# A change to a kernel

A Trainium2 kernel in raw Bass. Each change is traced through the code before it is run; then its result is given, and at the end why.

## The inputs

From the reference program:

~~~python
D_MODEL = 1024
BATCH = 1
SEQ = 512
DEPTH = 1
DEC_BATCH = 8
DEC_SEQ = 4
PAST_LEN = 2048
PAGE_SIZE = 128
HEAD_DIM = 64
N_SB_HEADS = 4
DIL_GROUPS = ((128, 1), (512, 4), (2048, 16))
N_DIL_GROUPS = 3
HEADS_PER_DIL_GROUP = 2
N_DIL_HEADS = N_DIL_GROUPS * HEADS_PER_DIL_GROUP
N_FOX_HEADS = 6
N_HEADS = N_SB_HEADS + N_DIL_HEADS + N_FOX_HEADS
N_KV_HEADS = N_SB_HEADS + N_FOX_HEADS
MIX_WIDTH = N_HEADS * HEAD_DIM
N_BRANCHES = 3
N_IN = 3 * MIX_WIDTH + N_FOX_HEADS + N_BRANCHES * D_MODEL
ATTN_SCALE = HEAD_DIM ** -0.5
ALIBI_MAX_EXP = 8.0
Q_BLOCK = 128
N_GROUPS = 4
EXPERTS_PER_GROUP = 4
N_EXPERTS = N_GROUPS * EXPERTS_PER_GROUP
TOP_K_FINE = 2
D_EXPERT = 256
N_MOD = 6
EPS = 1e-6
kernel_name = 'hybrid_sb_dilated_fox_hmoe_step'
~~~

The reference program's inputs, by name, type and shape:

~~~text
x_prompt: float32 [1, 512, 1024]
x_sample: float32 [8, 4, 1024]
cache_kv: float32 [160, 1, 128, 2, 10, 64]
cache_fox_logf: float32 [160, 1, 128, 6]
cache_dil1: float32 [8, 1, 128, 2, 2, 64]
cache_dil2: float32 [8, 1, 512, 2, 2, 64]
cache_dil3: float32 [8, 1, 2048, 2, 2, 64]
page_table: int32 [8, 16]
c_prompt: float32 [1, 1024]
c_sample: float32 [8, 1024]
norm1: float32 [1, 1024]
norm2: float32 [1, 1024]
w_mod: float32 [1, 1024, 6144]
b_mod: float32 [1, 6144]
w_in: float32 [1, 1024, 6150]
b_f: float32 [1, 6]
w_br_sb: float32 [1, 256, 1024]
w_br_dil: float32 [1, 128, 1024]
w_br_fox: float32 [1, 384, 1024]
w_o: float32 [1, 1024, 1024]
w_rg: float32 [1, 1024, 4]
b_rg: float32 [1, 4]
w_re: float32 [1, 1024, 16]
b_re: float32 [1, 16]
w1: float32 [1, 16, 1024, 256]
w3: float32 [1, 16, 1024, 256]
w2: float32 [1, 16, 256, 1024]
norm_f: float32 [1024]
~~~

## The kernel

This version passes the check below. Parts that the changes do not touch are left out, as marked.

~~~python
import numpy as np
import concourse.bass as bass
from concourse import mybir
from contextlib import ExitStack
F32 = mybir.dt.float32
I32 = mybir.dt.int32
ALU = mybir.AluOpType
ACT = mybir.ActivationFunctionType
AX = mybir.AxisListType.X
P = 128
D = 1024
KD = D // P
# ... lines 13 to 15 left out
TOK = SEQ + NB * NT
# ... lines 17 to 28 left out
DILATION = (1, 4, 16)
DIL_COLS = (256, 512, 512)
TOP = 2
CROWS = 64
OVER = 16
CHUNKS = NEXP + OVER
WSLOTS = 4
RING = 3
PAD_ROW = 4 * TOP * TOK
def const_table():
    parts, at = {}, 0
    r = np.arange(P)[:, None].astype(np.float64)
    c = np.arange(P)[None, :].astype(np.float64)
    tabs = {
        "ident": (r == c) * 1.0,
        "ones": np.ones((P, P)),
        "later_key": (r > c) * 1.0,
        "later_page": ((r > c) & (r // PAGES == c // PAGES)) * 1.0,
        "causal_add": np.where(c > r, NEG, 0.0),
        "strict_mul": (r < c) * 1.0,
    }
    for hh in range(2):
        for g in range(3):
            n = DIL_COLS[g]
            dist = r - (np.arange(n)[None, :] - (n - P))
            ok = (dist >= 0) & (dist % DILATION[g] == 0)
            if g == 0:
                ok &= dist <= 128
            tabs[f"dil{g}{hh}"] = np.where(ok, -SLOPES[g][hh] * dist, NEG)
    sd = np.zeros((P, 3, NT, 2))
    for g in range(3):
        for t in range(NT):
            for hh in range(2):
                dist = (128 + t - r[:, 0]) if g == 0 else DILATION[g] * (128 - r[:, 0])
                sd[:, g, t, hh] = np.where(dist <= 128 * DILATION[g], -SLOPES[g][hh] * dist, NEG)
    tabs["dil_past"] = sd.reshape(P, 24)
    nb = np.zeros((P, 64))
    sm = np.zeros((P, 16))
    for s in range(NT):
        for t in range(NT):
            for h in range(4):
                sm[s, 4 * h + t] = float(s < t)
            for h in range(NFOX):
                nb[s, 16 + 4 * h + t] = 0.0 if s <= t else NEG
            for g in range(3):
                for hh in range(2):
                    ok = (s <= t) if g == 0 else (s == t)
                    nb[s, 40 + 8 * g + 2 * t + hh] = -SLOPES[g][hh] * (t - s) if ok else NEG
    tabs["new_add"] = nb
    tabs["new_strict"] = sm
    sel = np.zeros((P, NFOX, P))
    for h in range(NFOX):
        sel[h, h] = 1.0
    tabs["pick_head"] = sel.reshape(P, NFOX * P)
    ids = np.zeros((P, 6 + P))
    ids[:, 0:5] = r + 128 * np.arange(5)
    ids[:, 5] = np.arange(P) // CROWS
    ids[:, 6:] = np.arange(P)
    tabs["moe_ids"] = ids
    tabs["fold"] = (np.arange(P)[:, None] % 32 == np.arange(32)[None, :]) * 1.0
    tabs["count4"] = np.tile(np.arange(4.0), (P, 5))
    for n, t in tabs.items():
        parts[n] = (at, at + t.shape[1])
        at += t.shape[1]
    return parts, np.concatenate([t for t in tabs.values()], axis=1).astype(np.float32)
SMALL = ("ident", "ones", "later_key", "later_page", "causal_add", "strict_mul", "dil_past", "new_add",
         "new_strict", "fold", "count4")
SERIES = {
    "forget_rows": ("lf_rowT", "lf_rowt", "lf_rows"),
    "past_steps": ("lf_tot", "lf_late", "lf_after", "lf_tr", "lf_past"),
    "own_keys": ("new_mm", "new_abs", "new_ln", "spn_ready", "new_a", "new_t", "new_exp", "new_ready",
                 "o_zero"),
    "routing": ("comb_ready", "rank_mm", "exp_id", "onehot_ready", "slots_mm", "slots_ready"),
    "rt_dve": ("rt_sub", "rt_d"),
    "rt_act": ("rt_exp", "rt_dexp"),
    "c_steps": ("c_e", "c_silu", "c_t", "cT_ready"),
    "f_steps": ("f_mm", "f_abs", "f_ln"),
    "xs_steps": ("xs_mm", "xs_part", "xs_fold"),
}
class Chain:
    def __init__(self, eng, sem):
        self.eng, self.sem, self.n, self.turn = eng, sem, 0, 0
    def __call__(self, ins):
        ins.then_inc(self.sem, 1)
        self.n += 1
        self.eng.wait_ge(self.sem, self.turn + self.n)
    def enter(self, i, per):
        self.turn, self.at, self.per = i * per, self.n, per
    def leave(self, turns):
        assert self.n - self.at == self.per, (self.n - self.at, self.per)
        self.turn, self.n = 0, self.at + turns * self.per
ARENA = 24128
def trunk_kernel(nc, I, O):
    parts, _ = const_table()
    ctx = ExitStack()
    with ctx:
        def sb(name, shape, dt=F32):
            return ctx.enter_context(nc.sbuf_tensor(name, shape, dt))
        sems = {}
        def sem(name):
            if name not in sems:
                sems[name] = ctx.enter_context(nc.semaphore(name))
            return sems[name]
        def done_at(name):
            for series, names in SERIES.items():
                if name in names:
                    return sem(series), names.index(name) + 1
        xT = sb("xT", [P, KD, TOK])
        hT = sb("hT", [P, KD, TOK])
        oT = sb("oT", [P, 6, TOK])
        modT = sb("modT", [P, 48, 9])
        vecT = sb("vecT", [P, 72])
        gainA = sb("gainA", [P, KD, 9])
        rstd = sb("rstd", [P, TOK])
        small = sb("small", [P, sum(parts[n][1] - parts[n][0] for n in SMALL)])
        wring = sb("wring", [P, 3, 4096])
        wr_sb = sb("wr_sb", [P, KD, 20])
        br_sb = sb("br_sb", [P, 20])
        qbd = sb("qbd", [P, NB, 64])
        wnew = sb("wnew", [NT, NB, 64])
        mnew = sb("mnew", [NT, NB, 32])
        spnew = sb("spnew", [NT, NB, 16])
        fox_past = sb("fox_past", [P, P, NFOX])
        ptab = sb("ptab", [1, P], I32)
        pidx = sb("pidx", [P, 1], I32)
        wf_sb = sb("wf_sb", [P, KD, NFOX])
        bf_sb = sb("bf_sb", [NFOX, 1])
        eps_sb = sb("eps_sb", [P, 1])
        ncn = sb("ncn", [NB * NT, NFOX])
        lfnew = sb("lfnew", [NT, NB, NFOX])
        arena = sb("arena", [P, ARENA])
        vs_d = nc.dram_tensor("v_sample_rows", [NB * NT, 1024], F32, kind="Internal").ap()
        h_d = nc.dram_tensor("expert_in_rows", [TOK, D], F32, kind="Internal").ap()
        y_d = nc.dram_tensor("expert_out_rows", [TOP * TOK, D], F32, kind="Internal").ap()
        gate_d = nc.dram_tensor("gate_tiles", [P, 24, TOK], F32, kind="Internal").ap()
        mod_d = nc.dram_tensor("mod_rows_late", [9, 4 * D], F32, kind="Internal").ap()
        nc_d = nc.dram_tensor("ncum_sample_rows", [NB * NT, NFOX], F32, kind="Internal").ap()
        cs = {}
        off = 0
        for n in SMALL:
            w = parts[n][1] - parts[n][0]
            cs[n] = small[:, off:off + w]
            off += w
        ident, ones, later_key, later_page = (cs[n] for n in ("ident", "ones", "later_key", "later_page"))
        def place(at, *shape):
            n = int(np.prod(shape))
            assert at + n <= ARENA, (at, shape)
            a = arena[:, at:at + n]
            if len(shape) == 2:
                a = a.rearrange("p (a b) -> p a b", b=shape[1])
            if len(shape) == 3:
# ... lines 180 to 254 left out
        gate_in = hT
# ... lines 256 to 262 left out
        flat_h = hT[:, :, :].rearrange("p a b -> p (a b)")
# ... lines 264 to 370 left out
        MODS = 4
# ... lines 372 to 386 left out
        def _(sp):
# ... lines 388 to 409 left out
            for c in range(MODS):
# ... lines 411 to 415 left out
            for t, (kind, c) in enumerate(MIXED):
                if t < 3:
                    sp.wait_ge(sem("w_used"), MODS - 2 + t)
# ... lines 419 to 421 left out
                chunk(MODS + t, (MODS + t) % 3, (wi if kind == "z" else wm)[:, 512 * c:512 * c + 512])
# ... lines 423 to 451 left out
            def shift_copy(g, b):
# ... lines 453 to 456 left out
                sp.dma_start(dst.rearrange("(s n) -> s n", s=16),
                             src.rearrange("(s n) -> s n", s=16)).then_inc(sem("shift"), 16)
# ... lines 459 to 606 left out
            sp.wait_ge(sem("shift"), 16 * 24)
# ... lines 608 to 644 left out
        def _(pool):
# ... lines 646 to 707 left out
            def settle():
                link(nc.gpsimd.tensor_tensor(carried[0:1, :], ones[0:1, 0:1], ones[0:1, 0:1], ALU.mult))
# ... lines 710 to 727 left out
                if c >= WSLOTS:
                    pool.wait_ge(sem("h_mm"), c - WSLOTS + 1)
                    pool.wait_ge(sem("y_mm"), c - WSLOTS + 1)
                    settle()
                for n, name in enumerate(("w1", "w3")):
                    pool.indirect_dma_start(
                        out=w13_at[slot][:, n, :], out_offset=None,
                        in_=I[name][0].rearrange("e (p k) f -> (e p) (k f)", p=P),
                        in_offset=bass.IndirectOffsetOnAxis(ap=w13_i[:, j:j + 1], axis=0),
                        bounds_check=NEXP * P - 1, oob_is_err=False).then_inc(sem(f"ld_e{slot}"), 16)
                for n in range(2):
                    pool.indirect_dma_start(
                        out=w2_at[slot][:, n, :], out_offset=None, in_=I["w2"][0].rearrange("e f d -> (e f) d"),
                        in_offset=bass.IndirectOffsetOnAxis(ap=w2_i[:, n, j:j + 1], axis=0),
                        bounds_check=NEXP * DE - 1, oob_is_err=False).then_inc(sem(f"ld_e{slot}"), 16)
            settle()
            gather(0)
            over_weights(1)
            for m in range(1, RING):
                gather(m)
            over_weights(3)
            for c in range(CHUNKS):
                scatter(c)
                if c % 2 == 0 and c // 2 + RING < CHUNKS // 2:
                    gather(c // 2 + RING)
                if c % 2 and c + WSLOTS < CHUNKS:
                    over_weights(c + WSLOTS)
        @block.tensor
        def _(pe):
            def mm(out, lhsT, rhs, start=True, stop=True, **k):
                return T.matmul(out, lhsT, rhs, start=start, stop=stop, **k)
            def mm_tokens(bank, lhsT, rhs, start, stop, rows=P):
                for s in range(2):
                    last = mm(psum[0:rows, bank + s, 0:HALF], lhsT, rhs[:, HALF * s:HALF * s + HALF], start, stop)
                return last
            pe.wait_ge(sem("ld_const"), 16 * 6)
            pe.wait_ge(sem("ld_c"), 16 * 6)
            pe.wait_ge(*done_at("c_silu"))
            for k in range(KD):
                T.transpose(banks[7][:, 9 * k:9 * k + 9], c_tmp[0:9, 128 * k:128 * k + 128], ident[0:9, 0:9])
            T.transpose(banks[7][:, 128:200], rows72[0:72, :], ident[0:72, 0:72]).then_inc(sem("c_steps"), 1)
            pe.wait_ge(sem("ld_x"), 32)
            for k in range(KD):
                if k >= 4:
                    pe.wait_ge(sem("x_evD" if k % 2 else "x_evA"), (k - 4) // 2 + 1)
                for i in range(4):
                    last = T.transpose(banks[k % 4][:, 128 * i:128 * i + 128], xin[:, i, 128 * k:128 * k + 128], ident)
                last.then_inc(sem("x_t"), 1)
            for k in range(KD):
                last = T.transpose(banks[4][:, 32 * k:32 * k + 32], xin[0:32, 4, 128 * k:128 * k + 128],
                                   ident[0:32, 0:32])
            last.then_inc(sem("x_t"), 1)
            def mod_chunk(u, bank):
                for r in range(2):
                    for q in range(4):
                        k = 2 * q + r
                        last = mm(banks[bank][32 * q:32 * q + 32, :], cT[:, k, :],
                                  wring[:, u, 512 * k:512 * k + 512], r == 0, r == 1, skip_group_check=True)
                last.then_inc(sem("w_used"), 1)
            def mod_fold(u, bank):
                mm(banks[bank][0:9, :], cs["fold"][:, 0:9], mod_rows[:, u, :]).then_inc(sem("mod_t"), 1)
            def mod_turn(u, bank):
                for j in range(4):
                    last = T.transpose(banks[bank][:, 128 * j:128 * j + 128], mod_rows[:, u, 128 * j:128 * j + 128], ident)
                last.then_inc(sem("mod_t"), 1)
            pe.wait_ge(*done_at("cT_ready"))
            pe.wait_ge(sem("x_evA"), 4)
            pe.wait_ge(sem("x_evD"), 4)
            for c in range(MODS):
                if c >= 3:
                    pe.wait_ge(sem("mod_ev"), c - 2)
                pe.wait_ge(sem(f"ld_w{c % 3}"), 16 * (c // 3 + 1))
                mod_chunk(c % 3, c % 3)
# ... lines 801 to 814 stand in the diff
            def fold_late():
                for c in folds:
                    pe.wait_ge(sem("mod_rows"), c + 1)
                    mod_fold(c % 3, 4 + c % 3)
                folds.clear()
            for t, (kind, c) in enumerate(MIXED):
                slot = (MODS + t) % 3
                pe.wait_ge(sem(f"ld_w{slot}"), 16 * ((MODS + t) // 3 + 1))
                if kind == "m":
                    pe.wait_ge(sem("mod_ev"), c - 2)
                    mod_chunk(slot, 4 + c % 3)
                    folds.append(c)
                    continue
                for j in range(4):
                    n = 4 * c + j
                    if n >= 2:
                        pe.wait_ge(sem("z_ev"), n - 1)
                    for k in range(KD):
                        w = wring[:, slot, 512 * k + 128 * j:512 * k + 128 * j + 128]
                        last = mm_tokens(2 * (n % 2), w, hT[:, k, :], k == 0, k == KD - 1)
                    last.then_inc(sem("z_mm"), 1)
                    if j == 0:
                        fold_late()
            fold_late()
            pe.wait_ge(sem("ld_f"), 32)
            pe.wait_ge(sem("mod_ev"), 12)
            for k in range(KD):
                last = mm_tokens(4, wf_sb[:, k, :], hT[:, k, :], k == 0, k == KD - 1, NFOX)
            last.then_inc(sem("f_steps"), 1)
            pe.wait_ge(*done_at("lf_tot"))
            mm(banks[7][:, 0:NFOX], later_page, lf_tot[:, 0, :]).then_inc(sem("past_steps"), 1)
            def gate_unit(u):
                t, half = u // 2, u % 2
                c = t // 2
                if u % 4 == 0:
                    slot, turn = gate_slot(c), (c - 1) // 3
                    pe.wait_ge(sem(f"ld_w{slot if c else 2}"), 16 * (7 + (turn + (slot == 2) if c else 0)))
                if u >= 4:
                    pe.wait_ge(sem("gate_ev"), u - 1)
                for k in range(KD):
                    last = mm(banks[gate_bank(u)][:, 0:HALF], gate_w[gate_slot(c)][:, k, 128 * (t % 2):128 * (t % 2) + 128],
                              hT[:, k, HALF * half:HALF * half + HALF], k == 0, k == KD - 1)
                last.then_inc(sem("gate_mm"), 1)
            pe.wait_ge(sem("z_ev"), 24)
            for u in FIRST:
                gate_unit(u)
            pe.wait_ge(*done_at("lf_after"))
            pe.wait_ge(sem("mod_ev"), 12)
            for h in range(NFOX):
                dst = banks[0][:, 128 * h:128 * h + 128] if h < 4 else banks[1][:, 128 * (h - 4):128 * (h - 3)]
                last = T.transpose(dst, lf_scan[:, h, :], ident)
            last.then_inc(sem("past_steps"), 1)
            pe.wait_ge(*done_at("lf_rowT"))
            for i in range(4):
                T.transpose(banks[6][:, 6 * i:6 * i + 6], logfT[0:6, 128 * i:128 * i + 128], ident[0:6, 0:6])
            T.transpose(banks[6][0:32, 24:30], logfT[0:6, SEQ:TOK], ident[0:6, 0:6])
            T.transpose(banks[6][0:32, 32:38], ncumT[0:6, SEQ:TOK], ident[0:6, 0:6]).then_inc(sem("forget_rows"), 1)
            pe.wait_ge(*done_at("lf_past"))
            for i in range(5):
                n = P if i < 4 else 32
                for g in range(4):
                    if i:
                        pe.wait_ge(sem("kt_ev" if g < 2 else "vt_ev"), 2 * (i - 1) + g % 2 + 1)
                    elif g >= 2:
                        pe.wait_ge(sem("gate_ev"), g - 1)
                    for j in range(4):
                        last = T.transpose(banks[g][0:n, 128 * j:128 * j + 128],
                                           zT[:, 8 + 4 * g + j, 128 * i:128 * i + n], ident)
                    last.then_inc(sem("kv_t"), 1)
            pe.wait_ge(sem("kt_ev"), 10)
            pe.wait_ge(sem("vt_ev"), 10)
            pe.wait_ge(*done_at("lf_rows"))
# ... lines 887 to 894 left out
            for h in range(4):
# ... lines 896 to 902 left out
                for n, kt in enumerate((3, 2, 1, 0)):
# ... lines 904 to 907 left out
                    for k2 in range(kt + 1, 4):
                        last = mm(bk[:, 128 * k2:SEQ], ones, sb_sp[h % 2][:, k2, 128 * k2:SEQ], False, k2 == 3)
# ... lines 910 to 1051 left out
            def column_max_back(i, b0):
                pe.wait_ge(sem("dg_ready"), i * 2 + (b0 + 1))
                mm(banks[6][:, 128:160], ones[0:32, :], s_dg[0:32, b0 % 2, :]).then_inc(sem("m_b"), 1)
            def sticks(i, b0):
# ... lines 1056 to 1059 left out
                mm(a, ones, s_y[:, 16:272], False, False)
                mm(a.rearrange("p (a b) -> p a b", b=16), ones[0:NT, :],
                   s_sn[0:NT, b0 % 2, :].unsqueeze(1).to_broadcast([NT, PAGES, 16]), False, True).then_inc(sem("a_mm"), 1)
            def sums(i, b0):
                pe.wait_ge(sem("r_ready"), i * 2 + (b0 + 1))
                mm(banks[6][:, 160:192], ones, s_r[:, b0 % 2, :], True, False)
                mm(banks[6][:, 160:192], ones[0:NT, :], s_rn[0:NT, b0 % 2, :], False, True).then_inc(sem("l_mm"), 1)
# ... lines 1067 to 1140 left out
            for n in range(GATES):
# ... lines 1142 to 1145 left out
                for k in kts:
                    last = mm_tokens(2 * (n % 4), wbr[:, k, 128 * m:128 * m + 128], oT[:, k, :], k == kts[0], k == kts[-1])
# ... lines 1148 to 1217 left out
            rb = r_b.rearrange("p i e -> p (i e)")
            mm(banks[1][:, 0:80], cs["strict_mul"], rb)
            last = mm(banks[1][:, 80:160], ones, rb)
            last.then_inc(sem("routing"), 1)
            pe.wait_ge(*done_at("onehot_ready"))
            for n in range(10):
                r = rows_of(n // TOP)
                last = mm(banks[7][:, 0:3 * CHUNKS], slot_oh[0:r, n, :], pay_c[0:r, n, :], n == 0, n == 9)
            last.then_inc(sem("routing"), 1)
            def turn_rows(c):
                m = c // 2
                pe.wait_ge(sem(f"ld_g{m % RING}"), 16 * (m // RING + 1))
                if c >= 2:
                    pe.wait_ge(sem("xg_ev"), c - 1)
                r = slice(CROWS * (c % 2), CROWS * (c % 2) + CROWS)
                for k in range(KD):
                    last = T.transpose(banks[c % 2][:, CROWS * k:CROWS * k + CROWS],
                                       xrow[r, m % RING, 128 * k:128 * k + 128], ident[r, r])
                last.then_inc(sem("xg_t"), 1)
            def hidden(c):
                slot = c % WSLOTS
                pe.wait_ge(sem("xg_ev"), c + 1)
                pe.wait_ge(sem(f"ld_e{slot}"), (64 if c % 2 else 48) * (c // WSLOTS + 1))
                if c >= 2:
                    pe.wait_ge(sem("hid_ready"), c - 1)
                for k in range(KD):
                    for side in range(2):
                        f0 = DE * k + P * side
                        last = mm(banks[2 + c % 2][CROWS * side:CROWS * side + CROWS, 0:256],
                                  xg[:, c % RING, CROWS * k:CROWS * k + CROWS], w13_at[slot][:, :, f0:f0 + P],
                                  k == 0, k == KD - 1, skip_group_check=True)
                last.then_inc(sem("h_mm"), 1)
            def turn_hidden(c):
                pe.wait_ge(sem("hid_ready"), c + 1)
                if c:
                    pe.wait_ge(sem("hidT_ev"), c)
                T.transpose(banks[4][:, 0:P], hidr[:, c % RING, :], ident).then_inc(sem("hid_t"), 1)
            def outputs(c):
                pe.wait_ge(sem("hidT_ev"), c + 1)
                if c >= 2:
                    pe.wait_ge(sem("yc_ev"), c - 1)
                for k in range(2):
                    for side in range(2):
                        last = mm(banks[5 + c % 2][CROWS * side:CROWS * side + CROWS, :],
                                  hidT[:, c % RING, CROWS * k:CROWS * k + CROWS],
                                  w2_at[c % WSLOTS][:, k, 512 * side:512 * side + 512],
                                  k == 0, k == 1, skip_group_check=True)
                last.then_inc(sem("y_mm"), 1)
            turn_rows(0)
            turn_rows(1)
            for c in range(CHUNKS):
                hidden(c)
                if c:
                    outputs(c - 1)
                if c + 2 < CHUNKS:
                    turn_rows(c + 2)
                turn_hidden(c)
            outputs(CHUNKS - 1)
        @block.scalar
        def _(act):
            link = Chain(act, sem("act_own"))
            def f(out, in_, fn, **k):
                return A.activation(out, in_, fn, **k)
            A.preload_act_table_set("natural_log_exp_and_others")
            act.wait_ge(sem("ld_c"), 16 * 6)
            f(c_tmp[0:9, :], c_raw[0:9, :], ACT.Exp, scale=-1.0).then_inc(sem("c_steps"), 1)
            for k in range(0, KD, 2):
                act.wait_ge(sem("x_t"), k + 1)
                A.copy(xT[:, k, 0:SEQ], banks[k % 4]).then_inc(sem("x_evA"), 1)
            def squares(updated=None):
                for k in range(KD):
                    if updated:
                        act.wait_ge(updated, k + 1)
                    f(hT[:, k, :], xT[:, k, :], ACT.Square).then_inc(sem("sq"), 1)
            def gain_and_shift(n, shift):
                for k in range(KD):
                    act.wait_ge(sem("x_normed"), KD * n + k + 1)
                    last = f(hT[:, k, 0:SEQ], hT[:, k, 0:SEQ], ACT.Identity, scale=gainA[:, k, 0:1],
                             bias=modT[:, shift + k, 0:1])
                last.then_inc(sem("h_ready"), 1)
            def norm_root(n):
                act.wait_ge(sem("ss"), n + 1)
                link(f(as_halves(rstd[:, :]), halves(5), ACT.Ln, scale=1.0 / D, bias=eps_sb[:, 0:1]))
                f(rstd[:, :], rstd[:, :], ACT.Exp, scale=-0.5).then_inc(sem("rs"), 1)
            act.wait_ge(sem("x_evD"), 4)
            act.wait_ge(sem("x_evD"), 5)
# ... lines 1304 to 1314 stand in the diff
                    act.wait_ge(sem("w_used"), c + 1)
                    act.wait_ge(sem("mod_t"), c - 2)
                    A.copy(mod_rows[:, c % 3, :], banks[4 + c % 3]).then_inc(sem("mod_rows"), 1)
                    continue
                for n in range(4 * c, 4 * c + 4):
                    act.wait_ge(sem("z_mm"), n + 1)
                    A.copy(as_halves(zT[:, n, :]), halves(2 * (n % 2))).then_inc(sem("z_ev"), 1)
            act.wait_ge(*done_at("f_abs"))
            link(f(fscr[0:NFOX, 2, :], fscr[0:NFOX, 1, :], ACT.Exp))
            f(fscr[0:NFOX, 3, :], fscr[0:NFOX, 2, :], ACT.Ln, bias=1.0).then_inc(sem("f_steps"), 1)
            def gate_out(u):
                t, half = u // 2, u % 2
                n = t // STAGE
                act.wait_ge(sem("gate_mm"), u + 1)
                if n >= 2 and u % (2 * STAGE) == 0:
                    act.wait_ge(sem(f"st_g{n % 2}"), 16 * (n // 2))
                A.copy(gate_st[:, t % (2 * STAGE), HALF * half:HALF * half + HALF], banks[gate_bank(u)][:, 0:HALF]
                       ).then_inc(sem("gate_ev"), 1)
            for u in FIRST:
                gate_out(u)
            for i in range(5):
                n = P if i < 4 else 32
                for g in range(2):
                    act.wait_ge(sem("kv_t"), 4 * i + g + 1)
                    A.copy(ktok[i][0:n, 512 * g:512 * g + 512], banks[g][0:n, :]).then_inc(sem("kt_ev"), 1)
            def stick_logs(h):
                tmp = sb_tmp[h % 2]
                for kt in range(4):
                    c = slice(128 * kt, SEQ)
                    act.wait_ge(sem("sb_abs"), 4 * h + kt + 1)
                    link(f(tmp[:, kt, c], tmp[:, kt, c], ACT.Exp))
                    f(tmp[:, kt, c], tmp[:, kt, c], ACT.Ln, bias=1.0).then_inc(sem("sb_ln"), 1)
            stick_logs(0)
            for h in range(4):
                if h < 3:
                    stick_logs(h + 1)
                for u in STICK[h]:
                    gate_out(u)
                for n, kt in enumerate((3, 2, 1, 0)):
                    zm = sb_zm[h % 2][:, kt, 128 * kt:SEQ]
                    act.wait_ge(sem("sba_read"), 4 * h + n + 1)
                    f(zm, zm, ACT.Exp).then_inc(sem("sb_exp"), 1)
                act.wait_ge(sem("sbo_mm"), h + 1)
                o = 64 * (h % 2)
                A.copy(oT[o:o + 64, h // 2, 0:SEQ], banks[6][o:o + 64, :]).then_inc(sem("sbo_ev"), 1)
            for h in range(NFOX):
                act.wait_ge(sem("nck_mm"), h + 1)
                A.copy(nck[h], banks[2 + h]).then_inc(sem("nck_ev"), 1)
            def weights(n):
                act.wait_ge(sem("mx_ready"), n + 1)
                s = sc_sb[:, n % 3, 0:units[n]["cols"]]
                f(s, s, ACT.Exp, bias=rowst[:, 1, n % 3:n % 3 + 1],
                  accum_out=rowst[:, 2, n % 3:n % 3 + 1]).then_inc(sem("ex"), 1)
            def own_logs():
                act.wait_ge(*done_at("new_abs"))
                link(f(own_ln[0:NT, :, :], own_ln[0:NT, :, :], ACT.Exp))
                f(own_ln[0:NT, :, :], own_ln[0:NT, :, :], ACT.Ln, bias=1.0).then_inc(sem("own_keys"), 1)
            def own_weights():
                act.wait_ge(*done_at("new_t"))
                f(wnew[:, :, 0:16], wnew[:, :, 0:16], ACT.Exp).then_inc(sem("own_keys"), 1)
            weights(0)
            weights(1)
            for n, u in enumerate(units):
                if n == 1:
                    own_logs()
                if n == 5:
                    own_weights()
                if n + 2 < NU:
                    weights(n + 2)
                gate_out(FILL[n][0])
                for tg in range(u["tg0"], u["tg1"]):
                    if tg % 2:
                        group_out(act, n, tg, A.copy, "tg_evA")
# ... lines 1388 to 1466 left out
            for n in range(1, 5):
                h2_stats(n)
                h2_turned(n - 1)
            h2_turned(4)
            act.wait_ge(*done_at("rt_sub"))
            f(r_ge, r_ge, ACT.Exp).then_inc(sem("rt_act"), 1)
            act.wait_ge(*done_at("rt_d"))
            f(r_w2, r_w2, ACT.Exp).then_inc(sem("rt_act"), 1)
            def features_out(c):
                act.wait_ge(sem("xg_t"), c + 1)
                if c >= RING:
                    act.wait_ge(sem("h_mm"), c - RING + 1)
                A.copy(xg[:, c % RING, :], banks[c % 2]).then_inc(sem("xg_ev"), 1)
            def gate_half(c):
                act.wait_ge(sem("h_mm"), c + 1)
                if c >= RING:
                    act.wait_ge(sem("hid_ready"), c - RING + 1)
                f(sil[:, c % RING, :], banks[2 + c % 2][:, 0:P], ACT.Silu).then_inc(sem("sil_ready"), 1)
            def hidden_out(c):
                act.wait_ge(sem("hid_t"), c + 1)
                if c >= RING:
                    act.wait_ge(sem("y_mm"), c - RING + 1)
                A.copy(hidT[:, c % RING, :], banks[4][:, 0:P]).then_inc(sem("hidT_ev"), 1)
            features_out(0)
            features_out(1)
            for c in range(CHUNKS):
                gate_half(c)
                if c + 2 < CHUNKS:
                    features_out(c + 2)
                hidden_out(c)
            A.preload_act_table_set("natural_log_exp_and_others")
            for n in range(5):
                act.wait_ge(sem("xo_ev"), n + 6)
                row_stats(n, 5)
        @block.vector
        def _(dve):
            link = Chain(dve, sem("dve_own"))
            def tt(out, a, b, op):
                return V.tensor_tensor(out, a, b, op)
            def ts(out, a, s1, s2, op0, op1=None):
                if op1 is None:
                    return V.tensor_scalar(out, a, s1, None, op0)
                return V.tensor_scalar(out, a, s1, s2, op0, op1)
            def stt(out, a, s, b, op0, op1):
                return V.scalar_tensor_tensor(out=out, in0=a, scalar=s, in1=b, op0=op0, op1=op1)
            V.memset(eps_sb[:, :], EPS)
            V.memset(cT, 0.0)
            V.memset(lf_one, 1.0)
            link(V.memset(qbd[:, :, :], 0.0))
            dve.wait_ge(*done_at("c_e"))
            link(ts(c_tmp[0:9, :], c_tmp[0:9, :], 1.0, None, ALU.add))
            link(V.reciprocal(c_tmp[0:9, :], c_tmp[0:9, :]))
            tt(c_tmp[0:9, :], c_tmp[0:9, :], c_raw[0:9, :], ALU.mult).then_inc(sem("c_steps"), 1)
            dve.wait_ge(*done_at("c_t"))
            V.tensor_copy(vecT[:, :], banks[7][:, 128:200])
            V.tensor_copy(cT[:, :, 0:9], banks[7][:, 0:72].rearrange("p (k n) -> p k n", n=9)).then_inc(sem("c_steps"), 1)
            dve.wait_ge(*done_at("cT_ready"))
            for k in range(1, KD, 2):
                dve.wait_ge(sem("x_t"), k + 1)
                V.tensor_copy(xT[:, k, 0:SEQ], banks[k % 4]).then_inc(sem("x_evD"), 1)
            dve.wait_ge(sem("x_t"), KD + 1)
            V.tensor_copy(xT[:, :, SEQ:TOK], banks[4][:, 0:256].rearrange("p (k n) -> p k n", n=32)
                          ).then_inc(sem("x_evD"), 1)
            dve.wait_ge(sem("ld_lf"), 16)
            for h in range(NFOX):
                last = V.tensor_tensor_scan(lf_scan[:, h, :], lf_one, lf_page[:, :, h], 0.0, ALU.mult, ALU.add)
            link(last)
            V.tensor_copy(lf_tot[:, 0, :], lf_scan[:, :, P - 1]).then_inc(sem("past_steps"), 1)
            dve.wait_ge(*done_at("lf_tot"))
            def mod_out(bank, j):
                parts4 = banks[bank].rearrange("p (j q n) -> p j n q", q=4, n=32)[:, :, 0:9, :]
                link(V.tensor_reduce(modT[:, j, :], parts4, AX, ALU.add))
                bm = vecT[:, j].unsqueeze(2).to_broadcast([P, 4, 9])
                return tt(modT[:, j, :], modT[:, j, :], bm, ALU.add)
            def gain(n, shift, norm):
                bn = vecT[:, norm:norm + 8].unsqueeze(2).to_broadcast([P, KD, 9])
                link(stt(gainA[:, :, :], modT[:, shift + 8:shift + 16, :], 1.0, bn, ALU.add, ALU.mult))
            def normed(n):
# ... lines 1545 to 1560 stand in the diff
            gain(0, 0, 48)
            modulate(0, 0)
            for c in range(MODS, 12):
                dve.wait_ge(sem("mod_t"), c + 1)
                dve.wait_ge(sem("ld_bm"), 64 * (c // 4))
                mod_sum(4 + c % 3, c % 4).then_inc(sem("mod_ev"), 1)
            dve.wait_ge(*done_at("f_mm"))
            dve.wait_ge(sem("ld_f"), 32)
            y, ya, yl = fscr[0:NFOX, 0, :], fscr[0:NFOX, 1, :], fscr[0:NFOX, 3, :]
            dve.wait_ge(sem("st_modrows"), 128)
            link(ts(as_halves(y), halves(4, NFOX), bf_sb[:, 0:1], None, ALU.add))
            stt(ya, y, -1.0, y, ALU.mult, ALU.min).then_inc(sem("f_steps"), 1)
            dve.wait_ge(*done_at("f_ln"))
            link(stt(logfT[0:NFOX, :], y, 0.0, yl, ALU.min, ALU.subtract))
            link(V.memset(ya, 1.0))
            V.tensor_tensor_scan(ncumT[0:NFOX, 0:SEQ], ya[:, 0:SEQ], logfT[0:NFOX, 0:SEQ], 0.0, ALU.mult, ALU.subtract)
            lfs = logfT[0:NFOX, SEQ:TOK].rearrange("p (b t) -> p b t", t=NT)
            ncs = ncumT[0:NFOX, SEQ:TOK].rearrange("p (b t) -> p b t", t=NT)
            last = link(ts(ncs[:, :, 0], lfs[:, :, 0], -1.0, None, ALU.mult))
            for t in range(1, NT):
                last = tt(ncs[:, :, t], ncs[:, :, t - 1], lfs[:, :, t], ALU.subtract)
                if t < NT - 1:
                    link(last)
            last.then_inc(sem("forget_rows"), 1)
            dve.wait_ge(*done_at("lf_rowT"))
            dve.wait_ge(*done_at("lf_late"))
            link(tt(lf_tot[:, 1, :], lf_tot[:, 0, :], banks[7][:, 0:NFOX], ALU.add))
            for h in range(NFOX):
                last = ts(lf_scan[:, h, :], lf_scan[:, h, :], -1.0, lf_tot[:, 1, h:h + 1], ALU.mult, ALU.add)
            last.then_inc(sem("past_steps"), 1)
            dve.wait_ge(*done_at("lf_tr"))
            V.tensor_copy(fox_past[:, :, 0:4].rearrange("p a h -> p h a"),
                          banks[0].rearrange("p (h a) -> p h a", h=4))
            V.tensor_copy(fox_past[:, :, 4:6].rearrange("p a h -> p h a"),
                          banks[1][:, 0:256].rearrange("p (h a) -> p h a", h=2)).then_inc(sem("past_steps"), 1)
            dve.wait_ge(*done_at("lf_rowt"))
            V.tensor_copy(lf_tok[:, 0:4, :], banks[6][:, 0:24].rearrange("p (i h) -> p i h", h=6))
            V.tensor_copy(lf_tok[0:32, 4, :], banks[6][0:32, 24:30])
            V.tensor_copy(ncn[:, :], banks[6][0:32, 32:38]).then_inc(sem("forget_rows"), 1)
            dve.wait_ge(sem("z_ev"), 24)
            for j, tile in enumerate(PAIR_TILES):
                for hh in range(2):
                    r = slice(64 * hh, 64 * hh + 64)
                    V.tensor_copy(qbd[r, :, 8 * j + 4 * hh:8 * j + 4 * hh + 4],
                                  zT[r, tile, SEQ:TOK].rearrange("p (b t) -> p b t", t=NT))
            for g in range(3):
                for hh in range(2):
                    r = slice(64 * hh, 64 * hh + 64)
                    last = V.tensor_copy(qbd[r, :, 40 + 8 * g + hh:48 + 8 * g:2],
                                         zT[r, 2 + g, SEQ:TOK].rearrange("p (b t) -> p b t", t=NT))
            last.then_inc(sem("qbd_ready"), 1)
            for i in range(5):
                n = P if i < 4 else 32
                for g in range(2):
                    dve.wait_ge(sem("kv_t"), 4 * i + g + 3)
                    V.tensor_copy(vtok[0:n, i, 512 * g:512 * g + 512], banks[2 + g][0:n, :]
                                  ).then_inc(sem("vt_ev"), 1)
            def stick_scores(h):
                zm, tmp = sb_zm[h % 2], sb_tmp[h % 2]
                if h >= 2:
                    dve.wait_ge(sem("sbo_mm"), h - 1)
                for kt in range(4):
                    c = slice(128 * kt, SEQ)
                    dve.wait_ge(sem("sbz_mm"), 4 * h + kt + 1)
                    ts(zm[:, kt, c], banks[kt][:, c], SCALE, None, ALU.mult).then_inc(sem("sbz_read"), 1)
                    dve.wait_ge(sem("sbz_read"), 4 * h + kt + 1)
                    stt(tmp[:, kt, c], zm[:, kt, c], -1.0, zm[:, kt, c], ALU.mult, ALU.min
                        ).then_inc(sem("sb_abs"), 1)
            stick_scores(0)
            for h in range(4):
                if h < 3:
                    stick_scores(h + 1)
                spl, zm, tmp = sb_sp[h % 2], sb_zm[h % 2], sb_tmp[h % 2]
                for kt in range(4):
                    c, dg = slice(128 * kt, SEQ), slice(128 * kt, 128 * kt + 128)
                    dve.wait_ge(sem("sb_ln"), 4 * h + kt + 1)
                    link(stt(spl[:, kt, c], zm[:, kt, c], 0.0, tmp[:, kt, c], ALU.max, ALU.add))
# ... lines 1638 to 1658 left out
            def logits(n):
# ... lines 1660 to 1663 left out
                for s, (tile, k0, cols, at) in enumerate(u["subs"]):
# ... lines 1665 to 1672 left out
                    stt(sc[:, at:at + cols], banks[c % 2][:, 0:cols], SCALE, bias, ALU.mult, ALU.add
# ... lines 1674 to 1681 left out
            def own_logits():
# ... lines 1683 to 1687 left out
                stt(own_ln[0:NT, :, :], wnew[:, :, 0:16], -1.0, wnew[:, :, 0:16], ALU.mult, ALU.min
                    ).then_inc(sem("own_keys"), 1)
                link(stt(wnew[:, :, 16:64], nv[:, :, 16:64], SCALE,
# ... lines 1691 to 1695 left out
            def own_softplus():
                dve.wait_ge(*done_at("new_ln"))
                link(stt(spnew[:, :, :], wnew[:, :, 0:16], 0.0, own_ln[0:NT, :, :], ALU.max, ALU.add))
# ... lines 1699 to 1730 left out
            def read_scores(i, b0, n):
# ... lines 1732 to 1742 left out
                else:
                    bias = cs["dil_past"]
                    last = stt(s_dl[:, par, 0:8], banks[5][:, 0:8], SCALE, bias[:, 0:8], ALU.mult, ALU.add)
                    for g in (1, 2):
                        for hh in range(2):
                            a = 32 * g + hh
                            c = slice(8 * g + hh, 8 * g + 8, 2)
                            last = stt(s_dl[:, par, c], banks[5][:, a:a + 391:130], SCALE, bias[:, c],
                                       ALU.mult, ALU.add)
                last.then_inc(sem("s_read"), 1)
            def start_softmax(i, b0):
# ... lines 1754 to 1756 left out
                stt(s_y[:, 0:256], z, -1.0, z, ALU.mult, ALU.min).then_inc(sem("z_abs"), 1)
# ... lines 1758 to 1766 left out
            def softplus(i, b0):
                z = s_w[:, b0 % 2, 0:256]
                dve.wait_ge(sem("z_ln"), i * 2 + (b0 + 1))
                link(stt(s_sp[:, 0:256], z, 0.0, s_y[:, 0:256], ALU.max, ALU.add))
# ... lines 1771 to 1881 left out
            for i in (0, 4):
                r = rows_of(i)
                last = stt(mod_row(2, i), mod_row(2, i), 1.0, rowtmp_n2[0:r, :], ALU.add, ALU.mult)
# ... lines 1885 to 1897 left out
            def normed_rows(n):
# ... lines 1899 to 1905 left out
                link(stt(h, x1(i), rs_col[0:r, i:i + 1], mod_row(2, i), ALU.mult, ALU.mult))
# ... lines 1907 to 1936 left out
            def first_max(val, mx, oh):
                link(V.tensor_reduce(mx, val, AX, ALU.max))
                link(tt(r_t, val, wide(mx), ALU.is_ge))
                link(stt(r_t, r_t, -100.0, count4, ALU.mult, ALU.add))
# ... lines 1941 to 1949 left out
            link(stt(r_es, r_oh1, NEG, r_es, ALU.mult, ALU.add))
# ... lines 1951 to 1963 left out
            link(stt(r_gg, r_w2, 1.0, r_gg, ALU.add, ALU.mult))
# ... lines 1965 to 1975 left out
            link(stt(r_over, row_ids[:, 1:9].unsqueeze(1).to_broadcast([P, NEXP, 8]), float(CROWS),
                     r_tot[:, 5, :].unsqueeze(2).to_broadcast([P, NEXP, 8]), ALU.mult, ALU.is_lt))
            link(V.tensor_reduce(r_n, r_over, AX, ALU.add))
            link(V.tensor_tensor_scan(r_end, ones[:, 0:NEXP], r_n, 0.0, ALU.mult, ALU.add))
# ... lines 1980 to 1997 left out
            link(stt(r_s, r_q, -float(CROWS), r_s, ALU.mult, ALU.add))
# ... lines 1999 to 2002 left out
            link(stt(r_ch, r_ch, 2.0, r_p1, ALU.mult, ALU.subtract))
            link(stt(r_ch, r_q, 1.0, r_ch, ALU.is_lt, ALU.mult))
# ... lines 2005 to 2021 left out
            def gated(c):
                dve.wait_ge(sem("sil_ready"), c + 1)
                stt(hidr[:, c % RING, :], banks[2 + c % 2][:, P:2 * P], gate_t[:, c:c + 1], sil[:, c % RING, :],
# ... lines 2025 to 2035 left out
            def last_rows(i):
                n = rows_of(i)
                dve.wait_ge(sem("rs"), i + 7)
                stt(orow[0:n, i, :], x1(i), rs_col[0:n, 5 + i:6 + i], normf_rows[0:n, :], ALU.mult, ALU.mult
# ... lines 2040 to 2071 left out
~~~

## The check

Each version is built for the chip and then run in the instruction-level simulator with its race detector on. The run must end, and the outputs must be finite and agree with the reference within bounds. A version can fail by a data race, a semaphore race, a deadlock, NaN or inf, wrong values, a read of memory that it has not written, or a refusal by the build. The simulator fills memory that was never written with NaN and refuses most reads of bytes that still belong to an earlier tile.

## Change 1, to the kernel above

~~~diff
--- before.py
+++ after.py
@@ -801,14 +801,13 @@
                 if c:
                     pe.wait_ge(sem("mod_rows"), c)
                     mod_turn((c - 1) % 3, (c - 1) % 3)
+                for k in ((0, 1, 2), (3, 4, 5), (6, 7), ())[c]:
+                    pe.wait_ge(sem("sq"), k + 1)
+                    last = mm_tokens(5, ones, hT[:, k, :], k == 0, k == KD - 1)
+                    if k == KD - 1:
+                        last.then_inc(sem("ss"), 1)
             pe.wait_ge(sem("mod_rows"), MODS)
             mod_turn((MODS - 1) % 3, (MODS - 1) % 3)
-            def norm_sums(n):
-                for k in range(KD):
-                    pe.wait_ge(sem("sq"), KD * n + k + 1)
-                    last = mm_tokens(5, ones, hT[:, k, :], k == 0, k == KD - 1)
-                last.then_inc(sem("ss"), 1)
-            norm_sums(0)
             pe.wait_ge(sem("h_ready"), 2)
             pe.wait_ge(sem("mod_ev"), MODS)
             folds = []
@@ -1304,11 +1303,12 @@
             act.wait_ge(sem("x_evA"), 4)
             squares()
             for c in range(MODS):
+                if c == MODS - 1:
+                    norm_root(0)
                 act.wait_ge(sem("w_used"), c + 1)
                 if c >= 3:
                     act.wait_ge(sem("mod_t"), c - 2)
                 A.copy(mod_rows[:, c % 3, :], banks[c % 3]).then_inc(sem("mod_rows"), 1)
-            norm_root(0)
             gain_and_shift(0, 0)
             for kind, c in MIXED:
                 if kind == "m":
@@ -1545,16 +1545,17 @@
                 dve.wait_ge(sem("rs"), n + 1)
                 for k in range(KD):
                     tt(hT[:, k, :], xT[:, k, :], rstd[:, :], ALU.mult).then_inc(sem("x_normed"), 1)
+            def modulate(n, shift):
                 dve.wait_ge(sem("x_normed"), KD * (n + 1))
-            def modulate(n, shift):
-                normed(n)
                 hs = hT[:, :, SEQ:TOK].rearrange("p k (b t) -> p k b t", t=NT)
                 link(tt(hs, hs, gainA[:, :, 1:9].unsqueeze(3).to_broadcast([P, KD, NB, NT]), ALU.mult))
                 tt(hs, hs, modT[:, shift:shift + 8, 1:9].unsqueeze(3).to_broadcast([P, KD, NB, NT]), ALU.add
                    ).then_inc(sem("h_ready"), 1)
             def mod_sum(bank, u):
                 return tt(bm_rows[0:9, u, :], banks[bank][0:9, :], bm_rows[0:9, u, :], ALU.add)
-            for c in range(4):
+            for c in range(MODS):
+                if c == MODS - 1:
+                    normed(0)
                 dve.wait_ge(sem("mod_t"), c + 1)
                 mod_out(c % 3, slice(4 * c, 4 * c + 4)).then_inc(sem("mod_ev"), 1)
             dve.wait_ge(sem("mod_ev"), 4)
~~~

### Trace

1. The hunks.
- Hunk 1 (TensorE): `norm_sums` and its call after the last `mod_turn` go. The same `sq` waits and `mm_tokens(5, ones, hT[:, k, :], ...)` move into the `MODS` loop, k = 0,1,2 at c=0, k = 3,4,5 at c=1, k = 6,7 at c=2, none at c=3; `ss` rises at k=7. Touches banks 5 and 6, `hT`, `sq`, `ss`.
- Hunk 2 (ScalarE): `norm_root(0)` moves from after the loop to the top of trip c=3. Touches `ss`, `rs`, `rstd`, `halves(5)`, `act_own`.
- Hunk 3 (VectorE): the wait on `x_normed` moves from `normed` into `modulate`; `normed(0)` is called at the top of trip c=3; `range(4)` becomes `range(MODS)`. Touches `rs`, `x_normed`, `hT`, `xT`, `rstd`, `mod_t`, `mod_ev`.

2. Removed names. The printed lines show one call each of `norm_sums` and `modulate`, both with n=0. The left-out lines may hold others and are not guessed at. The later normalisation in the printed code goes through `h2_stats`, `row_stats` and `normed_rows`. `MODS = 4`, so `range(MODS)` equals `range(4)` and the tuple has four entries for c = 0..3.

3. TensorE order after the change:
- c=0: `mod_chunk(0,0)` (`w_used`=1), norm k=0,1,2 (waits `sq` 1,2,3).
- c=1: chunk(1,1) (`w_used`=2), wait `mod_rows`>=1, turn(0,0) (`mod_t`=1), k=3,4,5.
- c=2: chunk(2,2) (`w_used`=3), wait `mod_rows`>=2, turn(1,1) (`mod_t`=2), k=6,7, `ss`=1.
- c=3: wait `mod_ev`>=1, wait `ld_w0`>=32, chunk(0,0) (`w_used`=4), wait `mod_rows`>=3, turn(2,2) (`mod_t`=3).
- After: wait `mod_rows`>=4, turn(0,0) (`mod_t`=4).
`ss` rises once, as before.

4. Is the spread accumulation group broken by a start flag in between? `mm_tokens(5, ...)` writes `psum[0:128, 5+s, 0:HALF]`, banks 5 and 6. The start flag is set at k=0 only, once per bank, and stop at k=7. The Trainium skill, page "PSUM — Partial Sum Buffer", states that a first matmul clears the written bits of only the bank holding its output, on the quadrants it writes. Between k=0 and k=7 TensorE issues `mod_chunk` and `mod_turn` on banks 0, 1, 2 only. The bits of banks 5 and 6 stay set, so k=1..7 add.

5. Does another engine touch banks 5 or 6 in the earlier window? Before the loop TensorE uses bank 7 (`c_tmp` transposes), banks 0 to 3 (x) and bank 4 (sample x). ScalarE and VectorE read those and, in the loop, `banks[c % 3]`. VectorE's read of bank 4 may overlap the norm matmuls, but it is a different bank. Banks 5 and 6 have no earlier reader.

6. Reads of `hT` by the norm matmuls. `squares()` writes `hT[:, k, :]` and raises `sq` to k+1; each matmul pair waits `sq`>=k+1. With n=0 the old value `KD * n + k + 1` is k+1. `squares()` needs only `x_evD`>=5 and `x_evA`>=4, which follow the `x_t` transposes before the loop, so `sq` can always reach 8. `ones` is covered by `pe.wait_ge(sem("ld_const"), 16 * 6)` at the top of the block.

7. Deadlock question on ScalarE: `norm_root(0)` now stands before the copy of trip 3. ScalarE order: copies 0,1,2 (waits `w_used` 1,2,3; `mod_rows`=3), then wait `ss`>=1, Ln, Exp (`rs`=1), then waits `w_used`>=4, `mod_t`>=1, copy 3. `ss` needs TensorE through trip c=2, which needs `mod_rows`>=2 and `sq`>=8. Both come earlier in ScalarE's stream. No cycle forms here.

8. Deadlock question on VectorE. Order: mod_out c=0,1,2 (waits `mod_t` 1,2,3; `mod_ev`=3), `normed(0)` (wait `rs`>=1), wait `mod_t`>=4, mod_out c=3.
- `mod_t`=3 needs TensorE trip 3: `mod_ev`>=1 (VectorE c=0, after `mod_t`=1), `mod_rows`>=3 (copy 2), and `ld_w0`>=32. The DMA loop body for the `MODS` chunks is left out; the change does not delay `w_used`=1 behind anything new.
- `rs`=1 follows step 7 and needs nothing from VectorE later than the x copies.
- `mod_t`=4 needs `mod_rows`=4, copy 3, which needs `rs` done on its own engine, `w_used`>=4, `mod_t`>=1.
Every wait is met by an increment that does not depend on it.

9. `normed(0)` overwrites `hT[:, k, :]`. Is the write after the squares and after TensorE's reads? The chain is `rs`>=1, from the Exp, behind `act.wait_ge(sem("ss"), n + 1)`. `ss` sits on the second matmul of k=7. The Trainium skill, page "TensorE: Matmul & The Clock Gate", states that matmuls start and end in program order, so all sixteen reads of `hT` are complete. Each of those waited on `sq`, so ScalarE's writes are complete as well. `rstd` is read after `rs`; `xT` after the same chain.

10. `norm_root(0)` and its neighbours. It reads banks 5 and 6 after `ss`, while TensorE works on banks 0 and 2 and VectorE reads banks 1 and 2. The Ln to Exp dependency on `rstd` is held by `link`. The copy before it writes `mod_rows[:, 2, :]`, the copy after it `mod_rows[:, 0, :]`, behind the unchanged `mod_t`>=1. `eps_sb` is set by VectorE's first memsets, ahead of a `link` and the `x_evD` increments that ScalarE awaits. The next TensorE writes to banks 4 to 6 come after `h_ready`>=2, which includes `gain_and_shift`, behind `x_normed` and so behind `rs`.

11. The moved wait on `x_normed`. `modulate` still begins with `dve.wait_ge(sem("x_normed"), KD * (n + 1))`, 8, before it rewrites the sample columns of `hT`. Between `normed(0)` and it stand mod_out c=3 (bank 0, `modT`, `vecT`) and `gain` (`gainA`), none touching `hT`.

12. A lost ordering. Before the change, `gain(0, 0, 48)` with its `link` ran ahead of `normed(0)`, so `x_normed` also told ScalarE that `gainA` and `modT` were written. Now `x_normed` 1..8 rise before mod_out c=3 and before `gain`. `gain_and_shift(0, 0)` waits only `act.wait_ge(sem("x_normed"), KD * n + k + 1)` and reads `scale=gainA[:, k, 0:1]` and `bias=modT[:, shift + k, 0:1]`.
- `modT[:, 0:8]` comes from mod_out c=0,1; c=1's closing add is unlinked but c=2's `link` follows it before `normed`.
- `gainA` is written by `link(stt(gainA[:, :, :], ...))` after `mod_ev`>=4. ScalarE's waits before its read are `ss`, `w_used`>=4, `mod_t`>=1 and `x_normed`. None follows `gain`. The whole ScalarE path from `squares()` to `gain_and_shift` is printed, so no unseen wait closes it.

13. Which comes first in time? After copy 3 raises `mod_rows` to 4, ScalarE needs only `x_normed`>=1. `gain` needs turn(0,0), all eight products of `normed`, mod_out c=3 and `mod_ev`>=4. ScalarE's k=0 read can start as soon as the first product lands, well ahead of VectorE's seven remaining products and the reduce. `gainA` is its own `sb` tensor with no earlier writer in the printed code, so that read meets bytes not yet written, and VectorE's later write is unordered with the reads.

14. Weighing. Deadlock, PSUM and `hT` questions close. The fault is the unordered pair on `gainA`: ScalarE's read in `gain_and_shift` and VectorE's write in `gain`. The missing order holds on every schedule. A read of unwritten memory or NaN depends on the read landing first, which is likely. The forecast is a data race on `gainA`, with an unwritten read as the next most likely report.

Verdict before the run: it fails with a data race (chance of passing: 3 in 100).

### Result

The version read memory that it had not written, or went out of bounds.

~~~text
RuntimeError: Attempt to read data for sbuf tensor gainA (id: 11) accessed memory that's uninitialized
~~~

## Trying a fix

Steps 12 and 13 found this: the uninitialized `gainA` (id 11) is ScalarE's `scale=gainA[:, k, 0:1]`, no longer behind `gain`. A repair needs an edge from `gain` to that read; VectorE's `h_ready` increment in `modulate` follows `gain` and its `link`, without touching the early `normed(0)`.

~~~diff
--- before.py
+++ after.py
@@ -1310,4 +1310,5 @@
                     act.wait_ge(sem("mod_t"), c - 2)
                 A.copy(mod_rows[:, c % 3, :], banks[c % 3]).then_inc(sem("mod_rows"), 1)
+            act.wait_ge(sem("h_ready"), 1)
             gain_and_shift(0, 0)
             for kind, c in MIXED:
~~~

ScalarE raises `h_ready` only after the new wait, so the count of 1 can come only from `modulate`, after `gain` and every `mod_out`. `modulate` needs copy 3, which ScalarE has already issued, so no cycle forms; TensorE still sees 2. The remaining risk is a left-out wait that relied on the old order of `ss`, `rs` or `x_normed`. That seems small. Chance of passing: 88 in 100.

The patched version passed the check.

The run confirms that with the wait on `h_ready` this check passes; the patched version was not run on a chip. The fault is cured, with more order than needed: ScalarE now also waits for both of `modulate`'s writes to the sample columns, so `gain_and_shift` no longer overlaps them. The early `normed(0)` stays. A count raised on the `stt` in `gain` would order less.

## Why change 1 failed

The rule comes from the message and the check: a read of memory never written can fail the version, as this read of `gainA` did. Before the change, `gain` and its `link` ran ahead of `normed(0)` on VectorE, so ScalarE's wait on `x_normed` covered the gains as well.

A chip could be harmed too (not run): the Trainium skill, page "Trainium Architecture — The Big Picture", states that engines synchronize only through semaphores, so ScalarE could scale `hT` by stale SBUF contents.

The trace in hindsight. Steps 12 and 13 reached the real cause; step 14 ranked its two reports wrongly: "The forecast is a data race on `gainA`, with an unwritten read as the next most likely report." It put the race first because the missing order "holds on every schedule". An unordered pair is complete only at its second access, here VectorE's write, while the unwritten read fails at the first.

The printed waits give the read the shorter path, though none of them forces it to come first. The write sits behind the completion of trip 3's copy into `mod_rows`, then `mod_turn`'s four transposes, `mod_out` and `mod_ev`>=4. The read directly follows that copy on ScalarE and waits only `x_normed`>=1. Step 13 itself noted "no earlier writer in the printed code", which points to a read of unwritten memory.

Step 5 has a harmless slip: "VectorE's read of bank 4 may overlap the norm matmuls". That read raises `x_evD` to 5, which ScalarE awaits before `squares()`, and the norm matmuls wait for `sq`. Step 10's "VectorE reads banks 1 and 2" leaves out bank 0, also harmlessly: `ss` does not wait for `mod_out` at c=0, but its bank is neither 5 nor 6.

To carry over. When a producer of a semaphore moves earlier on its engine, list every write that used to precede it and now follows it, and check which readers relied on that semaphore for them. If such a buffer has no earlier writer and the waits give the read the shorter path, expect a read of unwritten memory before any race report.
